# A change to a kernel

A Trainium2 kernel in raw Bass. Each change is traced through the code before it is run; then its result is given, and at the end why.

## The inputs

From the reference program:

~~~python
D_MODEL = 1024
BATCH = 1
SEQ = 256
DEPTH = 1
DEC_BATCH = 8
DEC_SEQ = 1
PAST_LEN = 1024
PAGE_SIZE = 128
GDN_HEADS = 8
GDN_DK = 128
GDN_DV = 128
CONV_WIDTH = 4
GDN_CHUNK = 64
GDN_QK_W = GDN_HEADS * GDN_DK
GDN_V_W = GDN_HEADS * GDN_DV
CONV_DIM = 2 * GDN_QK_W + GDN_V_W
MLA_HEADS = 8
Q_LORA = 512
KV_LORA = 512
QK_NOPE = 128
QK_ROPE = 64
V_HEAD = 128
MLA_V_W = MLA_HEADS * V_HEAD
ROPE_THETA = 10000.0
Q_BLOCK = 128
ATTN_SCALE = (QK_NOPE + QK_ROPE) ** -0.5
N_EXPERTS = 32
TOP_K = 4
D_EXPERT = 1024
SWIGLU_LIMIT = 7.0
SWIGLU_ALPHA = 1.702
EXPERT_BLOCK = 128
NORM_EPS = 1e-6
IN_SIZES = (CONV_DIM, GDN_V_W, GDN_HEADS, GDN_HEADS, Q_LORA, KV_LORA, QK_ROPE, D_MODEL, D_MODEL)
IN_COLS = CONV_DIM + GDN_V_W + 2 * GDN_HEADS + Q_LORA + KV_LORA + QK_ROPE + 2 * D_MODEL
kernel_name = 'hybrid_gdn_mla_moe_adaln_step'
~~~

The reference program's inputs, by name, type and shape:

~~~text
x_prompt: float32 [1, 256, 1024]
x_sample: float32 [8, 1, 1024]
c_prompt: float32 [1, 1024]
c_sample: float32 [8, 1024]
cache_kv: float32 [1, 80, 128, 512]
cache_pe: float32 [1, 80, 128, 64]
state_ssm: float32 [1, 8, 8, 128, 128]
state_conv: float32 [1, 8, 3, 3072]
page_table: int32 [8, 8]
norm_mix_w: float32 [1, 1024]
norm_ffn_w: float32 [1, 1024]
w_ada: float32 [1, 1024, 6144]
b_ada: float32 [1, 6144]
w_in: float32 [1, 1024, 7248]
conv_w: float32 [1, 3072, 4]
A_log: float32 [1, 8]
dt_bias: float32 [1, 8]
gdn_norm_w: float32 [1, 128]
w_o_gdn: float32 [1, 1024, 1024]
q_norm_w: float32 [1, 512]
kv_norm_w: float32 [1, 512]
w_uq: float32 [1, 512, 1536]
w_uk: float32 [1, 8, 512, 128]
w_uv: float32 [1, 8, 512, 128]
w_o_mla: float32 [1, 1024, 1024]
w_out: float32 [1, 1024, 1024]
w_router: float32 [1, 1024, 32]
b_router: float32 [1, 32]
w_gu: float32 [1, 32, 1024, 2048]
b_gu: float32 [1, 32, 2048]
w_dn: float32 [1, 32, 1024, 1024]
b_dn: float32 [1, 32, 1024]
w_ada_final: float32 [1024, 2048]
b_ada_final: float32 [2048]
norm_final_w: float32 [1024]
~~~

## The kernel

This version passes the check below. Parts that the changes do not touch are left out, as marked.

~~~python
from contextlib import ExitStack
import numpy as np
import concourse.bass as bass
from concourse import mybir
F32 = mybir.dt.float32
I32 = mybir.dt.int32
ALU = mybir.AluOpType
ACT = mybir.ActivationFunctionType
AX = mybir.AxisListType.X
AXY = mybir.AxisListType.XY
P = 128
D = 1024
KD = D // P
NPR = 256
NSA = 8
T = NPR + NSA
H = 8
CONVT = 3 * H
# ... lines 19 to 23 left out
ROPE = 64
# ... lines 25 to 27 left out
NE = 32
SLOT = 64
# ... lines 30 to 32 left out
FAR = 1024.0
LEVELS = 7
QK_V = (slice(0, 2 * H), slice(2 * H, 3 * H))
MOD_PRE = 10
# ... lines 37 to 40 left out
MOD_GDN = 3
DECAY_PARTS = ((0, 0, 0, 0, 5, 5, 12), (12, 0, 0, 5, 5, 5, 15))
# ... lines 43 to 48 stand in the diff
C_STR, C_PERM = C_U + P, C_U + 2 * P
C_LEV = C_PERM + P
C_COS = C_LEV + LEVELS * P
C_SIN = C_COS + T
C_NEG = C_SIN + T
C_IOTA = C_NEG + 384
# ... lines 55 to 62 left out
S_NMIX, S_NFFN, S_NFIN = 0, 8, 16
# ... lines 64 to 66 left out
S_DT = S_ALOG + 8
S_BR = S_DT + 8
S_CW = S_BR + NE
S_WSM = S_CW + CONVT * 4
WSM = 16 + ROPE + 32
S_CT = S_WSM + KD * WSM
NSMALL = S_CT + KD * 32
# ... lines 74 to 85 left out
def build_program(nc, t):
    ctx = ExitStack()
    with ctx:
        def sb(name, shape, dt=F32):
            return ctx.enter_context(nc.sbuf_tensor(name, shape, dt))
        def sem(name):
            return ctx.enter_context(nc.semaphore(name))
        ring = [sb(f"ring{i}", [P, CH]) for i in range(RING)]
        con = sb("con_sb", [P, NCONST])
        small = sb("small_sb", [P, NSMALL])
        xT = sb("xT_sb", [P, KD, T])
        hT = sb("hT", [P, KD, T])
        mod = sb("mod", [P, 64, 9])
        regA = sb("regA", [P, CONVT * T])
        regB = sb("regB", [P, H, T])
        samp = regB[:, 0:3, :].rearrange("p a b -> p (a b)")[:, 0:CONVT * 32].rearrange("p (m j b) -> p m j b", m=CONVT, j=4)
        regC = sb("regC", [P, 10240])
        pages_sb = sb("pages_sb", [1, NSA * PAGES], I32)
        banks = ctx.enter_context(nc.psum_tensor("banks", [P, 8, 512], F32))
        bank = [banks[:, i, :] for i in range(8)]
        ident = con[:, C_ID:C_ID + P]
        ones = con[:, C_ONE:C_ONE + P]
        upto = con[:, C_U:C_U + P]
        rankm = con[:, C_LEV:C_LEV + P]
        before = con[:, C_STR:C_STR + P]
# ... lines 111 to 115 left out
        wsm = small[:, S_WSM:S_WSM + KD * WSM].rearrange("p (k c) -> p k c", k=KD)
# ... lines 117 to 119 left out
        def cut(reg, at, *shape):
            n = 1
            for s in shape:
                n *= s
            v = reg[:, at:at + n]
            if len(shape) == 2:
                v = v.rearrange("p (a b) -> p a b", b=shape[1])
            if len(shape) == 3:
                v = v.rearrange("p (a b c) -> p a b c", b=shape[1], c=shape[2])
            return v
# ... lines 130 to 195 left out
        h2tok = cut(regC, 0, 3, KD, P)
        acc = regB
        yout = cut(regC, 0, KD, T)
# ... lines 199 to 205 stand in the diff
        gate = cut(regA, 712, 3, NE)
        maskT = cut(regA, 808, T)
        gateT = cut(regA, 1072, T)
        m1T = cut(regA, 1336, T)
        cntc = cut(regA, 1600, 8)
        ge1 = cut(regA, 1657, NJ1)
        rr = cut(regA, 1706, 3, NJ1)
        gg = cut(regA, 1853, 3, NJ1)
# ... lines 214 to 219 stand in the diff
        upc = cut(regA, 4376, 512)
        sgm = cut(regA, 4888, 512)
        act_ = cut(regA, 5400, 512)
        pick = cut(regA, 5912, SLOT)
        owner = cut(regA, 5976, NJ1)
# ... lines 225 to 227 left out
        ahead_half = hT[:, :, :].rearrange("p k t -> p (k t)")[:, 0:CH // 2]
        ytok = cut(regC, 7512, 512)
        brow = cut(regC, 8100, 2 * 512)
# ... lines 231 to 236 stand in the diff
        ksr = cut(regC, 1024, 2, P)
        vnr = cut(regC, 1280, 2, P)
# ... lines 239 to 244 left out
        modA2 = cut(regC, 9420, KD, 9)
# ... lines 246 to 249 left out
        root_ready = sem("root_ready")
# ... lines 251 to 256 left out
        h_ready = sem("h_ready")
# ... lines 258 to 272 left out
        def stage(name):
            if name not in names:
# ... lines 275 to 283 stand in the diff
            for line, steps in once_steps.items():
                if name in steps:
                    return stage(line), steps.index(name) + 1
# ... lines 287 to 322 left out
        pe_mm = nc.tensor.matmul
# ... lines 324 to 346 left out
        ytok_copied = sem("ytok_copied")
        scattered = sem("scattered")
        acc_added = sem("acc_added")
        moe_line = sem("moe_line")
# ... lines 351 to 356 stand in the diff
        LAST_BANKS = (0, 2, 4, 0)
        last_order = [q + 4 * y for q in range(4) for y in range(2)]
        def number_of_items(eng):
            eng.wait_ge(*once("items_ready"))
# ... lines 361 to 370 left out
        def moe_loads(sp):
# ... lines 372 to 381 left out
            sp.wait_ge(ytok_copied, 1)
# ... lines 383 to 397 left out
            sp.wait_ge(stage("h2_turned"), 6)
# ... lines 399 to 411 left out
            with sp.If(K > NE):
                with sp.Fori(NE, NJ) as j:
                    with sp.If(j < K):
# ... lines 415 to 421 stand in the diff
                               rhs=h2tok[r, i, 4 * y:4 * y + 4, :].rearrange("p k c -> p (k c)"),
                               start=first, stop=(i == 1), skip_group_check=True)
                return mm
# ... lines 425 to 432 left out
            def scatter(j):
                pe.wait_ge(ytok_copied, j + 1)
                pe.wait_ge(selT_copied, j + 1)
                for q in range(4):
# ... lines 437 to 439 left out
                    for y in range(2):
                        r = slice(SLOT * y, SLOT * (y + 1))
# ... lines 442 to 452 stand in the diff
                    if isinstance(j, int) and j == 1 and c == 0:
# ... lines 454 to 478 left out
                for x in range(4):
                    u, y = x // 2, x % 2
                    mm = pe_mm(bank[u][SLOT * y:SLOT * (y + 1), :], lhsT=pick[NE * u:NE * (u + 1), :],
# ... lines 482 to 488 stand in the diff
                    pe.transpose(bank[6][:, P * i:P * (i + 1)], selg[:, i, :, :].rearrange("p a s -> p (a s)"), ident)
                pe_mm(bank[6][:, NPR:T], lhsT=selg[:, 2, :, :].rearrange("p a s -> p (a s)"),
                      rhs=ident[:, SROW], start=True, stop=True).then_inc(selT_turned, 1)
# ... lines 492 to 516 left out
            pe.wait_ge(ytok_copied, K + 1)
# ... lines 518 to 593 left out
        def _(sp):
# ... lines 595 to 608 left out
            for n in range(NCH):
# ... lines 610 to 646 left out
                elif SSM <= n < SSM + 2:
                    sp.dma_start(dst[:, :], t["ssm"][n - SSM, :, :]).then_inc(slot_in[n % RING], 16)
# ... lines 649 to 657 stand in the diff
        def _(pe):
            pe.wait_ge(inputs_in, 64)
            pe.wait_ge(sq_ready, 1)
            for k in range(KD):
                mm = pe_mm(bank[4][:, 0:T], lhsT=ones, rhs=hT[:, k, :], start=(k == 0), stop=(k == KD - 1))
            mm.then_inc(ss_ready, 1)
            def idle_products(b, n):
                for i in range(n):
                    pe_mm(bank[b][:, 0:T], lhsT=ones, rhs=con[:, 0:T], start=True, stop=True)
            def square_sum(b, k, before):
                pe.wait_ge(sq_ready, before + k + 1)
# ... lines 669 to 677 left out
            def turn_mod(i, b, at=0):
                pe.wait_ge(mod_row, i + 1)
                pe.transpose(bank[b][:, at:at + P], mrow[:, i % 2, :], ident).then_inc(mod_turned, 1)
# ... lines 681 to 706 left out
            for m in range(CONVT):
# ... lines 708 to 713 left out
                if m == 2 * H + 4:
                    pe.wait_ge(l2sq, 2 * H)
                    for i in range(2 * H):
                        mm = pe_mm(group_sum(i, slice(0, NPR)), lhsT=row_sum(i // 4, 4), rhs=sqb[:, i, :], start=(i < 4), stop=(i >= 2 * H - 4),
                                   skip_group_check=True)
                    mm.then_inc(l2ss, 1)
                if m == 2 * H + 5:
                    pe.wait_ge(l2sq, 2 * H + 1)
                    for i in range(2 * H):
                        mm = pe_mm(group_sum(i, slice(NPR, T)), lhsT=row_sum(i // 4, 4), rhs=sq_s[:, i, :], start=(i < 4), stop=(i >= 2 * H - 4),
                                   skip_group_check=True)
# ... lines 725 to 774 left out
            for c in range(2):
# ... lines 776 to 817 left out
                first = MOD_PRE + MOD_GDN * c
# ... lines 819 to 949 left out
            for h in range(H):
                mm = pe_mm(bank[3][32 * (h % 4):32 * (h % 4) + 2, 0:T], lhsT=row_sum(h // 4, 2), rhs=oM[:, h, :], start=(h < 4), stop=(h >= 4),
                           skip_group_check=True)
# ... lines 953 to 1071 left out
            for h in range(H + 1):
# ... lines 1073 to 1082 left out
                if h == H - 1:
                    for k in range(LORA):
                        mm = pe_mm(bank[7][0:NSA, k * P:(k + 1) * P], lhsT=latT[:, k, NPR:T], rhs=ident, start=True, stop=True)
                    mm.then_inc(once("ltok_ready")[0], 1)
# ... lines 1087 to 1089 left out
                if h >= 1:
# ... lines 1091 to 1099 left out
                    pe.transpose(w[:, 256:384], mp[j % 2][:, 256:384], ident).then_inc(stage("pa_turned"), 1)
# ... lines 1101 to 1104 left out
                if h >= 1:
                    pe.wait_ge(stage("pa_pcopied"), j + 1)
                    if j >= 2:
                        pe.wait_ge(stage("pa_out"), j - 1)
# ... lines 1109 to 1114 stand in the diff
                    rhs = (oG, hT, hT, oM, yA)[m // 8]
                    weights(pe, n)
# ... lines 1117 to 1119 left out
                    if m == 24:
                        pe.wait_ge(*once("os_copied"))
# ... lines 1122 to 1126 left out
                    for k in range(KD):
                        mm = pe_mm(bank[4 + m % 2][:, 0:T], lhsT=chunk_k(n, m % 4, k), rhs=rhs[:, k, :], start=(k == 0), stop=(k == KD - 1))
# ... lines 1129 to 1134 stand in the diff
                    pe.wait_ge(stage("s_exp"), 1)
                    new_scores(1)
# ... lines 1137 to 1152 left out
                pe_mm(bank[7][0:NSA, 0:P], lhsT=ps_[q][:, 1024:1032], rhs=ident, start=True, stop=True).then_inc(stage("p_turned"), 1)
# ... lines 1154 to 1177 left out
            for g in range(2):
                for k in range(LORA):
                    for j in range(4):
                        h = 4 * g + j
# ... lines 1182 to 1223 stand in the diff
                for k in range(i):
                    pe_mm(out, lhsT=ones[:, 0:rows], rhs=sel[:, k, :], start=(k == 0), stop=False)
                return pe_mm(out, lhsT=rankm[0:rows, 0:rows], rhs=sel[0:rows, i, :], start=(i == 0), stop=True)
# ... lines 1227 to 1242 stand in the diff
                pe_mm(bank[5][0:NE, 0:P], lhsT=sel[:, 0, :], rhs=before, start=True, stop=True)
                pe_mm(bank[5][0:NE, P:NPR], lhsT=sel[:, 0, :], rhs=ones, start=True, stop=False)
                pe_mm(bank[5][0:NE, P:NPR], lhsT=sel[:, 1, :], rhs=before, start=False, stop=True)
                pe_mm(bank[5][0:NE, NPR:T], lhsT=sel[:, 0, :], rhs=ones[:, 0:NSA], start=True, stop=False)
                pe_mm(bank[5][0:NE, NPR:T], lhsT=sel[:, 1, :], rhs=ones[:, 0:NSA], start=False, stop=False)
                pe_mm(bank[5][0:NE, NPR:T], lhsT=last, rhs=before[0:NSA, 0:NSA], start=False, stop=True).then_inc(stage("route"), 1)
                pe.wait_ge(stage("blocks"), 1)
                pe_mm(bank[7][0:NE, 1:2], lhsT=before[0:NE, 0:NE], rhs=cntc[0:NE, 0:1], start=True, stop=True)
                pe_mm(bank[7][0:1, 2:3], lhsT=cntc[0:NE, 0:1], rhs=ones[0:NE, 0:1], start=True, stop=True).then_inc(stage("route"), 1)
            def more_products():
                pe.wait_ge(*once("e1h_ready"))
                pe_mm(bank[7][NE:2 * NE, 32:32 + NX], lhsT=ident[0:NE, 0:NE], rhs=e1h[0:NE, 0:NX], start=True, stop=True)
                pe_mm(bank[7][0:1, 8:8 + NX], lhsT=con[0:NE, C_E:C_E + 1], rhs=e1h[0:NE, 0:NX], start=True, stop=True).then_inc(stage("route"), 1)
                pe.wait_ge(*once("m1_ready"))
                for i, (a, b) in enumerate(tiles):
                    pe_mm(bank[5][tok_tiles[i][1], NX * i:NX * (i + 1)], lhsT=m1T[0:NE, a:b], rhs=e1h[0:NE, 0:NX], start=True, stop=True)
                pe.wait_ge(selT_copied, 1)
# ... lines 1260 to 1266 stand in the diff
            pe.wait_ge(sq_ready, 1 + 2 * KD + 1)
            mm = pe_mm(bank[7][:, 0:KD * NSA].rearrange("p (k b) -> p k b", k=KD), lhsT=ones, rhs=msq2[:, :, NPR:T], start=True, stop=True)
            mm.then_inc(ss_ready, 1)
        @block.scalar
        def _(act):
            line = [0]
            def link(ins):
                line[0] += 1
                ins.then_inc(act_line, 1)
                act.wait_ge(act_line, line[0])
            A = nc.scalar.activation
            act.wait_ge(inputs_in, 64)
            A(hT[:, :, :], xT[:, :, :], ACT.Square).then_inc(sq_ready, 1)
            def modulate_prompt(r, out, sh, A9):
                for k in range(ACT_K):
                    act.wait_ge(stage("normed"), r * NORM_STEPS + 1 + (KD if r == 0 else k + 1))
                    A(out[:, k, 0:NPR], out[:, k, 0:NPR], ACT.Identity, scale=A9[:, k, 0:1], bias=mod[:, sh + k, 0:1]).then_inc(stage("modulated"), 1)
# ... lines 1284 to 1286 left out
            act.wait_ge(*once("upad_zero"))
            root(rsb[:, 0, :], bank[4][:, 0:T], 1.0 / D).then_inc(root_ready, 1)
            def mod_rows(i, b):
# ... lines 1290 to 1292 left out
                A(mrow[:, i % 2, :], bank[b][:, 0:P], ACT.Copy).then_inc(mod_row, 1)
# ... lines 1294 to 1503 left out
            def evacuate(first, last):
                for m in range(first, last):
                    act.wait_ge(stage("out_ready"), m + 1)
                    b = bank[4 + m % 2][:, 0:T]
                    if m < 8:
                        A(yA[:, m, :], b, ACT.Copy).then_inc(stage("out_evac"), 1)
# ... lines 1510 to 1515 left out
            for q in range(2):
# ... lines 1517 to 1525 left out
                A(pT9[0:NSA, :], bank[7][0:NSA, 0:P], ACT.Copy).then_inc(stage("pT_copied"), 1)
                evacuate(16 * q + 4, 16 * q + 8)
                act.wait_ge(stage("ol_ready"), q + 1)
                A(orow[:, :], bank[6][:, :], ACT.Copy).then_inc(stage("orow_copied"), 1)
# ... lines 1530 to 1536 left out
                    evacuate(10, 16)
            act.wait_ge(*once("os_ready"))
# ... lines 1539 to 1562 stand in the diff
                act.wait_ge(stage("x2_ready"), i + 1)
                A(msq2[:, m, 0:NPR], xT[:, m, 0:NPR], ACT.Square).then_inc(sq_ready, 1)
            act.wait_ge(stage("x2_ready"), KD + 1)
# ... lines 1566 to 1575 stand in the diff
            line = [0]
            V = nc.vector
            def link(ins):
                line[0] += 1
                ins.then_inc(dve_line, 1)
                dve.wait_ge(dve_line, line[0])
            def normalised(r, x, out, rs):
                dve.wait_ge(root_ready, (1, 6, 7)[r])
                link(V.reciprocal(rs, rs))
                for k in range(KD):
                    V.tensor_tensor(out[:, k, :], x[:, k, :], rs, ALU.mult).then_inc(stage("normed"), 1)
            def norm_scale(sc, nw, A9):
                V.scalar_tensor_tensor(A9, mod[:, sc:sc + KD, :], 1.0, small[:, nw:nw + KD].unsqueeze(2).to_broadcast([P, KD, 9]),
                                       ALU.add, ALU.mult).then_inc(stage("normed"), 1)
            def modulate_rest(r, out, sh, A9):
                dve.wait_ge(stage("normed"), r * NORM_STEPS + 1 + KD)
                for k in range(ACT_K, KD):
                    V.tensor_scalar(out[:, k, 0:NPR], out[:, k, 0:NPR], A9[:, k, 0:1], mod[:, sh + k, 0:1], ALU.mult, ALU.add).then_inc(stage("normed"), 1)
                link(V.tensor_tensor(out[:, :, NPR:T], out[:, :, NPR:T], A9[:, :, 1:9], ALU.mult))
                dve.wait_ge(stage("normed"), (r + 1) * NORM_STEPS)
                dve.wait_ge(stage("modulated"), (r + 1) * ACT_K)
                V.tensor_tensor(out[:, :, NPR:T], out[:, :, NPR:T], mod[:, sh:sh + KD, 1:9], ALU.add).then_inc(h_ready, 1)
                dve.wait_ge(h_ready, r + 1)
            def norm_mod(r, x, out, sc, sh, nw, rs, A9):
                norm_scale(sc, nw, A9)
                normalised(r, x, out, rs)
                modulate_rest(r, out, sh, A9)
# ... lines 1603 to 1634 left out
                V.tensor_tensor(qkvT[:, r, NPR:T], smt[:, 0, r, :], smt[:, 1, r, :], ALU.mult).then_inc(once(("qk_silu", "v_silu")[part])[0], 1)
# ... lines 1636 to 1691 left out
            V.tensor_copy(cumc[:, :, :], bank[6][:, CUM:CUM + 32].rearrange("p (c e) -> p c e", c=2)).then_inc(once("cum_read")[0], 1)
# ... lines 1693 to 1711 left out
            for c in range(2):
# ... lines 1713 to 1736 left out
                first = MOD_PRE + MOD_GDN * c
# ... lines 1738 to 1877 left out
            for q in range(2):
# ... lines 1879 to 1890 left out
                if q == 0:
                    dve.wait_ge(stage("out_evac"), 8)
                    for m in range(8):
                        dve.wait_ge(stage("gate_sig"), m + 1)
# ... lines 1895 to 1905 stand in the diff
                link(V.scalar_tensor_tensor(xT[:, m, 0:NPR], b[:, 0:NPR], mod[:, 16 + m, 0:1], xT[:, m, 0:NPR], ALU.mult, ALU.add))
# ... lines 1907 to 1953 stand in the diff
                link(V.tensor_reduce(cntc[0:NE, 5:6], ge1[0:NE, 0:5], AX, ALU.add))
                V.tensor_scalar(cntc[0:NE, 0:1], cntc[0:NE, 5:6], -1.0, 0.0, ALU.add, ALU.max).then_inc(stage("blocks"), 1)
                dve.wait_ge(stage("route"), 3)
                link(V.tensor_copy(gateT[0:NE, :], bank[6][0:NE, 0:T]))
                link(V.tensor_copy(selT[0:NE, :], bank[6][0:NE, 0:T]))
                V.tensor_copy(selT[SLOT:SLOT + NE, :], bank[6][SLOT:SLOT + NE, 0:T]).then_inc(selT_copied, 1)
# ... lines 1960 to 1962 left out
                dve.wait_ge(stage("route"), 4)
                link(V.tensor_copy(maskT[0:NE, :], bank[4][0:NE, 0:T]))
                dve.wait_ge(stage("route"), 5)
# ... lines 1966 to 1970 left out
                V.scalar_tensor_tensor(e1h[0:NE, 0:NX], jrow, cntc[0:NE, 2:3], ge1[0:NE, 0:NX], ALU.is_lt, ALU.mult).then_inc(once("e1h_ready")[0], 1)
                V.scalar_tensor_tensor(m1T[0:NE, :], bank[5][0:NE, 0:T], cntc[0:NE, 3:4], maskT[0:NE, :], ALU.add, ALU.mult).then_inc(once("m1_ready")[0], 1)
                dve.wait_ge(stage("route"), 6)
                link(V.tensor_copy(items[0:1, 1 + NE:1 + NJ1], bank[7][0:1, 8:8 + NX]))
                link(V.tensor_copy(owner[NE:2 * NE, NE:NJ1], bank[7][NE:2 * NE, 32:32 + NX]))
                V.tensor_scalar(items[0:1, 0:1], bank[7][0:1, 2:3], float(NE), None, ALU.add).then_inc(once("items_ready")[0], 1)
                dve.wait_ge(stage("route"), 7)
# ... lines 1978 to 1987 left out
                dve.wait_ge(*once("items_ready"))
# ... lines 1989 to 1996 left out
            for q in range(4):
                dve.wait_ge(scattered, K * 4 + (q + 1))
                b = LAST_BANKS[q]
                link(V.tensor_tensor(last_s[:, q, :, :], banks[:, b:b + 2, NPR:T], gate_s[:, q, :, 1:9], ALU.mult))
                for y in range(2):
                    m = q + 4 * y
                    V.scalar_tensor_tensor(xT[:, m, 0:NPR], bank[b + y][:, 0:NPR], mod[:, 40 + m, 0:1], xT[:, m, 0:NPR],
# ... lines 2004 to 2010 stand in the diff
            dve.wait_ge(root_ready, 7)
            link(V.reciprocal(mrs2[:, 0:NPR], mrs2[:, 0:NPR]))
            dve.wait_ge(root_ready, 8)
            link(V.reciprocal(mrs2[:, NPR:T], mrs2[:, NPR:T]))
            for m in range(KD):
                V.scalar_tensor_tensor(yout[:, m, 0:NPR], xT[:, m, 0:NPR], modA2[:, m, 0:1], mrs2[:, 0:NPR],
                                       ALU.mult, ALU.mult).then_inc(stage("normed"), 1)
# ... lines 2018 to 2021 left out
                if m == 2:
                    V.tensor_tensor(y_s, y_s, mod[:, 48:56, 1:9], ALU.add).then_inc(h_ready, 1)
        @block.gpsimd
        def _(pool):
            pool.wait_ge(h_ready, 1)
            pool.wait_ge(silu_done, CONVT)
            pool.wait_ge(*once("v_silu"))
# ... lines 2029 to 2038 left out
            pool.wait_ge(*once("kpe_rot"))
            pool.dma_start(t["o_kpe"], kpeT[0:ROPE, :]).then_inc(stored, 16)
# ... lines 2041 to 2053 left out
def lay_out(i):
    f = np.float32
    def cols(w, c0, n):
# ... lines 2057 to 2077 left out
    con = np.zeros((P, NCONST), f)
# ... lines 2079 to 2104 left out
    small = np.empty((P, NSMALL), f)
# ... lines 2106 to 2165 left out
~~~

## The check

Each version is built for the chip and then run in the instruction-level simulator with its race detector on. The run must end, and the outputs must be finite and agree with the reference within bounds. A version can fail by a data race, a semaphore race, a deadlock, NaN or inf, wrong values, a read of memory that it has not written, or a refusal by the build. The simulator fills memory that was never written with NaN and refuses most reads of bytes that still belong to an earlier tile.

## Change 1, to the kernel above

~~~diff
--- before.py
+++ after.py
@@ -43,6 +43,7 @@
 LX_BANK, P2_BANK, P3_BANK = 4, 6, 0
 ACT_K = 5
 NORM_STEPS = 1 + 2 * KD - ACT_K
+FFN_STEPS = NORM_STEPS + 1 + KD
 C_ID, C_ONE, C_EPS = 0, 128, 256
 C_FIRST = C_EPS + 1
 C_U = C_FIRST
@@ -199,7 +200,6 @@
         lg = cut(regA, 0, 3, NE)
         ex = cut(regA, 96, 3, NE)
         sel = cut(regA, 192, 3, NE)
-        eqm = cut(regA, 288, 3, NE)
         pre = [cut(regA, 384 + 144 * i, 3, 48) for i in range(2)]
         v8 = cut(regA, 672, 3, 8)
         rst = cut(regA, 700, 4, 3)
@@ -214,6 +214,15 @@
         self_ = cut(regA, 2000, 3, SLOT)
         selg = cut(regA, 2192, 3, 2, SLOT)
         selT = cut(regA, 2576, T)
+        shrow = cut(regA, 3864, D)
+        lT = cut(regA, 4888, T)
+        shw = cut(regA, 5400, NE)
+        shl = cut(regA, 5432, 3, NE)
+        stack = cut(regA, 5528, NE)
+        rsc = cut(regA, 5560, 4)
+        sdiag = cut(regA, 5564, NSA + 1)
+        swhich = cut(regA, 5573, NSA + 1)
+        eqm = cut(regA, 5582, 3, 48)
         gtok = cut(regA, 2840, 512)
         hg = cut(regA, 3352, 4, P)
         gmn = cut(regA, 3864, 512)
@@ -231,6 +240,7 @@
         items = sb("items", [1, 64], I32)
         msq2 = cut(regC, 4000, KD, T)
         mrs2 = cut(regC, 9150, T)
+        mrs2x = cut(regC, 9150, T + 1)
         last_s = cut(regC, 9500, 8, NSA).rearrange("p (q y) c -> p q y c", y=2)
         x32 = cut(regC, 0, CONVT, 32)
         krow = cut(regC, 4724, 2, P)
@@ -275,9 +285,9 @@
                 names[name] = sem(name)
             return names[name]
         once_steps = {
-            "pe_steps": ("ab_made", "cum_ready", "oss_turned", "kpe_ready", "kpe_turned", "qlat_ready", "ltok_ready", "os_ready", "os_turned", "logits"),
-            "act_steps": ("qk_sig", "v_sig", "x32_ready", "krow_copied", "kpe_copied", "osr_copied", "os_copied"),
-            "dve_steps": ("upad_zero", "qk_silu", "v_silu", "cum_read", "kpe_rot", "v8_ready", "e1h_ready", "m1_ready", "items_ready"),
+            "pe_steps": ("ab_made", "cum_ready", "oss_turned", "kpe_ready", "kpe_turned", "qlat_ready", "ltok_ready", "os_ready", "shw_ready", "os_turned", "shl_ready", "logits", "cols", "lg_ready"),
+            "act_steps": ("qk_sig", "v_sig", "x32_ready", "krow_copied", "kpe_copied", "osr_copied", "os_copied", "shrow_copied"),
+            "dve_steps": ("upad_zero", "qk_silu", "v_silu", "cum_read", "kpe_rot", "shw_biased", "lT_copied", "sdiag_ready", "rsc_ready", "v8_ready", "e1h_ready", "m1_ready", "items_ready"),
             "pool_steps": ("x32_zero",),
         }
         def once(name):
@@ -351,6 +361,7 @@
         wgu = t["w_gu"].rearrange("e (p k) n -> e p (k n)", p=P)
         wdn = t["w_dn"].rearrange("e (c p r) n -> e c p (r n)", c=2, p=P)
         SROW = slice(64, 64 + NSA)
+        GROW = slice(64, 64 + NSA + 1)
         tok_tiles = ((0, slice(0, P)), (1, slice(0, P)), (2, SROW))
         HALF = D // 2
         SCATTER_BANKS = (6, 2, 4, 6)
@@ -415,7 +426,7 @@
                         e = sp.value_load(items[0:1, bass.ds(j + 1, 1)], min_val=0, max_val=NE - 1)
                         first_chunk(j, e)
                         later_chunks(j, e)
-        def moe_tensor(pe, more_selections, more_products):
+        def moe_tensor(pe, more_gates, more_selections, more_products):
             def gather_tile(i, r, first):
                 for y in range(2):
                     mm = pe_mm(bank[2][SLOT * y:SLOT * (y + 1), :], lhsT=self_[r, i, :],
@@ -442,11 +453,12 @@
                         mm = pe_mm(bank[b + y][:, 0:T], lhsT=ytok[r, P * q:P * (q + 1)], rhs=selT[r, :], start=True, stop=True)
                     mm.then_inc(scattered, 1)
             pe.wait_ge(sel_new, 1)
-            gather_tile(2, SROW, True)
+            gather_tile(2, GROW, True)
             gather_prompt()
-            more_selections()
+            more_gates()
             pe.wait_ge(gtok_copied, 1)
             turn_gathered(0, 4).then_inc(g_turned, 1)
+            more_selections()
             def item(j):
                 pe.wait_ge(hg_ready, j + 1)
                 for c in range(4):
@@ -482,7 +494,7 @@
                                rhs=brow[NE * u:NE * (u + 1), HALF * y:HALF * (y + 1)], start=False, stop=True, skip_group_check=True)
                     if y == 1:
                         mm.then_inc(gu_ready, 1)
-                gather_tile(2, SROW, True)
+                gather_tile(2, GROW, True)
                 gather_prompt()
                 pe.wait_ge(selg_new, j + 1)
                 for i in range(2):
@@ -649,9 +661,9 @@
                 else:
                     sp.dma_start(dst[:, :], t["wpre"][wp_index(n), :, :]).then_inc(slot_in[n % RING], 16)
             moe_loads(sp)
-            sp.wait_ge(h_ready, 3)
+            sp.wait_ge(h_ready, 2)
             for first, last in ((0, 4), (4, 7), (7, KD)):
-                sp.wait_ge(stage("modulated"), 2 * ACT_K + last)
+                sp.wait_ge(stage("modulated"), ACT_K + last)
                 sp.dma_start(t["o_y"][:, first:last, :], yout[:, first:last, :]).then_inc(stage("y_stored"), 16)
             sp.wait_ge(stage("y_stored"), 64)
         @block.tensor
@@ -1109,6 +1121,12 @@
                     o = bank[4 + j % 2]
                     pe_mm(o[:, 0:NPR], lhsT=vtok[:, 0, j * P:(j + 1) * P], rhs=mpT[j % 2][:, 0:NPR], start=True, stop=False)
                     pe_mm(o[:, P:NPR], lhsT=vtok[:, 1, j * P:(j + 1) * P], rhs=mpT[j % 2][:, NPR:384], start=False, stop=True).then_inc(stage("pa_ready"), 1)
+            def logits(y):
+                pe.wait_ge(stage("normed"), NORM_STEPS + 1 + 4 * (y + 1))
+                for g in range(4):
+                    mm = pe_mm(bank[7][NE * g:NE * (g + 1), 0:T], lhsT=wsm[:, 4 * y + g, 16 + ROPE:WSM], rhs=hT[:, 4 * y + g, :],
+                               start=(y == 0), stop=(y == 1), skip_group_check=True)
+                return mm
             def project(first, last):
                 for m in range(first, last):
                     n = (OG, GA, GB, OM, WO)[m // 8] + m % 8 // 4
@@ -1129,6 +1147,13 @@
                     mm.then_inc(stage("out_ready"), 1)
                     if m >= 33:
                         square_sum(6, m - 33, 1)
+                    if m == 27:
+                        pe.wait_ge(*once("shw_biased"))
+                        pe_mm(bank[2][:, 64:64 + NE], lhsT=ones[0:1, :], rhs=shw[0:1, :], start=True, stop=True)
+                        pe_mm(bank[2][0:NSA, 96:96 + NE], lhsT=ident[0:NSA + 1, 1:NSA + 1], rhs=shw[0:NSA + 1, :],
+                              start=True, stop=True).then_inc(once("shl_ready")[0], 1)
+                    if m == 37:
+                        logits(0)
             for q in range(2):
                 bs = range(4 * q, 4 * q + 4)
                 if q == 1:
@@ -1182,42 +1207,54 @@
                         mm = pe_mm(bank[0][32 * j:32 * j + NSA, P * g:P * (g + 1)], lhsT=olat[:, k, h, :], rhs=wv2[:, k, h * P:(h + 1) * P],
                                    start=(k == 0), stop=(k == LORA - 1), skip_group_check=True)
             mm.then_inc(once("os_ready")[0], 1)
+            for k in range(KD):
+                pe_mm(bank[2][0:NSA + 1, 0:NE], lhsT=mod[:, 24 + k, :], rhs=wsm[:, k, 16 + ROPE:WSM], start=(k == 0), stop=(k == KD - 1))
+            for k in range(KD):
+                mm = pe_mm(bank[1 + 2 * (k // 4)][0:NSA + 1, P * (k % 4):P * (k % 4 + 1)], lhsT=mod[:, 24 + k, :], rhs=ident, start=True, stop=True)
+            mm.then_inc(once("shw_ready")[0], 1)
             pe.wait_ge(*once("osr_copied"))
             for g in range(2):
                 mm = pe.transpose(bank[7][:, P * g:P * (g + 1)], osr[:, P * g:P * (g + 1)], ident)
             mm.then_inc(once("os_turned")[0], 1)
             project(24, 40)
+            tiles = ((0, P), (P, NPR), (NPR, T))
+            turned = {(0, 0): 0, (1, 0): 1, (0, 1): 2, (1, 1): 3}
+            def turn_early(i, ks):
+                a, b = tiles[i]
+                for k in ks:
+                    mm = pe_mm(bank[turned[i, 0]][:, k * P:(k + 1) * P], lhsT=hT[:, k, a:b], rhs=ident, start=True, stop=True)
+                return mm
+            def turn_late(i):
+                a, b = tiles[i]
+                for k in range(4):
+                    mm = pe.transpose(bank[turned[i, 1]][:, k * P:(k + 1) * P], hT[:, 4 + k, a:b], ident)
+                return mm
+            turn_early(0, range(4)).then_inc(stage("h2_turned"), 1)
+            turn_early(1, range(2))
             square_sum(6, KD - 1, 1).then_inc(ss_ready, 1)
-            tiles = ((0, P), (P, NPR), (NPR, T))
-            idle_products(3, 9)
-            for k in range(KD):
-                if k < ACT_K:
-                    pe.wait_ge(stage("modulated"), ACT_K + k + 1)
-                else:
-                    pe.wait_ge(stage("normed"), NORM_STEPS + 1 + KD + k - ACT_K + 1)
-                for i in range(2):
-                    pe_mm(bank[5 + i][:, 0:NE], lhsT=hT[:, k, P * i:P * i + P], rhs=wsm[:, k, 16 + ROPE:WSM],
-                          start=(k == 0), stop=(k == KD - 1), skip_group_check=True)
-            pe.wait_ge(h_ready, 2)
-            for k in range(KD):
-                mm = pe_mm(bank[7][0:NSA, 0:NE], lhsT=hT[:, k, NPR:T], rhs=wsm[:, k, 16 + ROPE:WSM],
-                           start=(k == 0), stop=(k == KD - 1), skip_group_check=True)
-            mm.then_inc(once("logits")[0], 1)
-            def turn_tokens(i):
-                a, b = tiles[i]
-                for y in range(2):
-                    q = 2 * i + y
-                    if q >= 4:
-                        pe.wait_ge(stage("h2_copied"), q - 3)
-                    for k in range(4):
-                        if i < 2:
-                            mm = pe.transpose(bank[q % 4][:, k * P:(k + 1) * P], hT[:, 4 * y + k, a:b], ident)
-                        else:
-                            mm = pe_mm(bank[q % 4][SROW, k * P:(k + 1) * P], lhsT=hT[:, 4 * y + k, a:b], rhs=ident, start=True, stop=True)
-                    mm.then_inc(stage("h2_turned"), 1)
-            for i in range(3):
-                turn_tokens(i)
-            idle_products(4, 3)
+            logits(1).then_inc(once("logits")[0], 1)
+            turn_early(1, range(2, 4)).then_inc(stage("h2_turned"), 1)
+            pe.wait_ge(root_ready, 6)
+            for i in range(2):
+                pe_mm(bank[6][:, 396 + i:397 + i], lhsT=mrs2[0:1, P * i:P * (i + 1)], rhs=ones[0:1, 0:1], start=True, stop=True)
+            pe_mm(bank[6][0:NSA, 398:399], lhsT=mrs2[0:1, NPR:T], rhs=ones[0:1, 0:1], start=True, stop=True)
+            pe_mm(bank[6][GROW, 399:400], lhsT=mrs2x[0:1, NPR:T + 1], rhs=ones[0:1, 0:1], start=True, stop=True).then_inc(once("cols")[0], 1)
+            pe.wait_ge(*once("lT_copied"))
+            for i, (a, b) in enumerate(tiles):
+                mm = pe_mm(bank[6][0:b - a, 300 + NE * i:300 + NE * (i + 1)], lhsT=lT[:, a:b], rhs=stack[:, :], start=True, stop=True)
+            mm.then_inc(once("lg_ready")[0], 1)
+            for i in range(2):
+                turn_late(i).then_inc(stage("h2_turned"), 1)
+            pe.wait_ge(*once("sdiag_ready"))
+            pe.wait_ge(*once("shrow_copied"))
+            for y in range(2):
+                b = (4, 7)[y]
+                pe_mm(bank[b][GROW, :], lhsT=sdiag[0:NSA + 1, :], rhs=shrow[0:NSA + 1, 512 * y:512 * (y + 1)], start=True, stop=False,
+                      skip_group_check=True)
+                for k in range(4):
+                    mm = pe_mm(bank[b][SROW, k * P:(k + 1) * P], lhsT=hT[:, 4 * y + k, NPR:T], rhs=ident, start=False, stop=True,
+                               skip_group_check=True)
+                mm.then_inc(stage("h2_turned"), 1)
             pe.wait_ge(stage("sel_ready"), 1)
             last = sel[0:NSA, 2, :]
             def ranks(out, i, rows):
@@ -1227,16 +1264,17 @@
             ranks(bank[5][:, 0:NE], 0, P)
             ranks(bank[5][:, NE:2 * NE], 1, P)
             ranks(bank[5][SROW, 2 * NE:3 * NE], 2, NSA).then_inc(stage("route"), 1)
+            pe.wait_ge(stage("h2_copied"), 6)
             pe_mm(bank[7][0:NE, 0:1], lhsT=sel[:, 0, :], rhs=ones[:, 0:1], start=True, stop=False)
             pe_mm(bank[7][0:NE, 0:1], lhsT=sel[:, 1, :], rhs=ones[:, 0:1], start=False, stop=False)
             pe_mm(bank[7][0:NE, 0:1], lhsT=last, rhs=ones[0:NSA, 0:1], start=False, stop=True).then_inc(stage("route"), 1)
-            pe.wait_ge(stage("sel_ready"), 2)
-            pe.wait_ge(stage("h2_copied"), 6)
-            for i, (a, b) in enumerate(tiles):
-                pe.transpose(bank[6][0:NE, a:b], gate[0:b - a, i, :], ident[0:b - a, 0:b - a])
-                pe_mm(bank[6][SLOT:SLOT + NE, a:b], lhsT=gate[0:b - a, i, :], rhs=ident[0:b - a, 0:b - a], start=True, stop=True,
-                      skip_group_check=True)
-            pe_mm(bank[4][SROW, 0:NE], lhsT=ident[0:NSA, 0:NSA], rhs=gate[0:NSA, 2, :], start=True, stop=True).then_inc(stage("route"), 1)
+            def more_gates():
+                pe.wait_ge(stage("sel_ready"), 2)
+                for i, (a, b) in enumerate(tiles):
+                    pe.transpose(bank[6][0:NE, a:b], gate[0:b - a, i, :], ident[0:b - a, 0:b - a])
+                    pe_mm(bank[6][SLOT:SLOT + NE, a:b], lhsT=gate[0:b - a, i, :], rhs=ident[0:b - a, 0:b - a], start=True, stop=True,
+                          skip_group_check=True)
+                pe_mm(bank[4][SROW, 0:NE], lhsT=ident[0:NSA, 0:NSA], rhs=gate[0:NSA, 2, :], start=True, stop=True).then_inc(stage("route"), 1)
             def more_selections():
                 for i, (a, b) in enumerate(tiles):
                     pe.transpose(bank[4][0:NE, a:b], sel[0:b - a, i, :], ident[0:b - a, 0:b - a])
@@ -1260,7 +1298,7 @@
                 for i, (a, b) in enumerate(tiles):
                     mm = pe_mm(bank[4][tok_tiles[i][1], NX * i:NX * (i + 1)], lhsT=gateT[0:NE, a:b], rhs=e1h[0:NE, 0:NX], start=True, stop=True)
                 mm.then_inc(stage("route"), 1)
-            moe_tensor(pe, more_selections, more_products)
+            moe_tensor(pe, more_gates, more_selections, more_products)
             for i, m in enumerate(last_order):
                 pe.wait_ge(sq_ready, 1 + KD + i + 1)
                 pe_mm(bank[6][:, 0:NPR], lhsT=ones, rhs=msq2[:, m, 0:NPR], start=(i == 0), stop=(i == KD - 1))
@@ -1539,24 +1577,24 @@
             A(osr[:, :], bank[0][:, 0:2 * P], ACT.Copy).then_inc(once("osr_copied")[0], 1)
             act.wait_ge(*once("os_turned"))
             A(oM[:, :, NPR:T], bank[7][:, 0:2 * P].rearrange("p (h b) -> p h b", h=H)[:, :, 0:NSA], ACT.Copy).then_inc(once("os_copied")[0], 1)
+            act.wait_ge(*once("shw_ready"))
+            A(shrow[0:NSA + 1, 0:512], bank[1][0:NSA + 1, :], ACT.Copy)
+            A(shrow[0:NSA + 1, 512:D], bank[3][0:NSA + 1, :], ACT.Copy).then_inc(once("shrow_copied")[0], 1)
             for k in range(KD):
                 act.wait_ge(stage("out_evac"), 17 + k)
                 A(msq2[:, k, :], xT[:, k, :], ACT.Square).then_inc(sq_ready, 1)
             act.wait_ge(ss_ready, 2)
             root(mrs2[:, :], bank[6][:, 0:T], 1.0 / D).then_inc(root_ready, 1)
-            modulate_prompt(1, hT, 24, modA2)
-            def copy_tokens(first, last):
-                for i in range(first, last):
-                    act.wait_ge(stage("h2_turned"), i + 1)
-                    r = slice(0, P) if i < 4 else SROW
-                    A(h2tok[r, i // 2, :, 64 * (i % 2):64 * (i % 2) + 64],
-                      bank[i % 4][r, :].rearrange("p (x k) -> p k x", k=KD), ACT.Copy).then_inc(stage("h2_copied"), 1)
             act.wait_ge(stored, 64)
-            copy_tokens(0, 1)
+            act.wait_ge(*once("rsc_ready"))
+            for n, (i, y, b, r, scale) in enumerate(((0, 0, 0, slice(0, P), 0), (1, 0, 1, slice(0, P), 1), (0, 1, 2, slice(0, P), 0),
+                                                     (1, 1, 3, slice(0, P), 1), (2, 0, 4, GROW, 3), (2, 1, 7, GROW, 3))):
+                act.wait_ge(stage("h2_turned"), n + 1)
+                A(h2tok[r, i, :, 64 * y:64 * y + 64], bank[b][r, :].rearrange("p (x k) -> p k x", k=KD), ACT.Copy,
+                  scale=rsc[r, scale:scale + 1]).then_inc(stage("h2_copied"), 1)
             act.wait_ge(*once("v8_ready"))
             for i in range(3):
                 A(ex[:, i, :], lg[:, i, :], ACT.Exp, bias=rst[:, 0, i:i + 1]).then_inc(stage("route_exp"), 1)
-            copy_tokens(1, 6)
             moe_scalar(act)
             link(root(mrs2[:, 0:1], con[:, C_ONE:C_ONE + 1], 1.0))
             for i, m in enumerate(last_order):
@@ -1566,10 +1604,10 @@
             A(msq2[:, :, NPR:T], xT[:, :, NPR:T], ACT.Square).then_inc(sq_ready, 1)
             act.wait_ge(ss_ready, 3)
             root(mrs2[:, 0:NPR], bank[6][:, 0:NPR], 1.0 / D).then_inc(root_ready, 1)
-            act.wait_ge(stage("normed"), 2 * NORM_STEPS + 2)
+            act.wait_ge(stage("normed"), FFN_STEPS + 2)
             root(mrs2[:, NPR:T], mrs2[:, NPR:T], 1.0 / D).then_inc(root_ready, 1)
             for m in range(KD):
-                act.wait_ge(stage("normed"), 2 * NORM_STEPS + m + 3)
+                act.wait_ge(stage("normed"), FFN_STEPS + m + 3)
                 A(yout[:, m, 0:NPR], yout[:, m, 0:NPR], ACT.Identity, bias=mod[:, 48 + m, 0:1]).then_inc(stage("modulated"), 1)
         @block.vector
         def _(dve):
@@ -1895,11 +1933,27 @@
                         V.tensor_tensor(yA[:, m, :], yA[:, m, :], gsig[:, m % 2, :], ALU.mult).then_inc(stage("gated"), 1)
                         dve.wait_ge(stage("gated"), m + 1)
             dve.wait_ge(stage("gate_sig"), 16)
+            dve.wait_ge(*once("shw_ready"))
+            V.tensor_tensor(shw[0:NSA + 1, :], bank[2][0:NSA + 1, 0:NE], small[0:NSA + 1, S_BR:S_BR + NE], ALU.add).then_inc(once("shw_biased")[0], 1)
+            norm_scale(32, S_NFFN, modA2[:, :, :])
+            link(V.tensor_reduce(stack[:, :], ident.rearrange("p (g e) -> p e g", g=4), AX, ALU.add))
+            link(V.tensor_scalar(swhich[0:NSA + 1, 0:NSA], ident[0:NSA + 1, 1:NSA + 1], ident[0:NSA + 1, 0:1], None, ALU.subtract))
+            link(V.tensor_copy(swhich[0:NSA + 1, NSA:NSA + 1], ident[0:NSA + 1, 0:1]))
+            link(V.memset(mrs2x[:, T:T + 1], 1.0))
+            link(V.scalar_tensor_tensor(rankm, ident, -FAR, before, ALU.mult, ALU.add))
+            slots = con[:, C_IOTA:C_IOTA + SLOT]
+            link(V.tensor_scalar(slots, slots, -FAR, None, ALU.add))
+            for u in range(2):
+                link(V.tensor_copy(owner[NE * u:NE * (u + 1), 0:NE], ident[NE * u:NE * (u + 1), NE * u:NE * (u + 1)]))
+            V.memset(ytok[:, :], 0.0).then_inc(ytok_copied, 1)
             for m in range(8):
                 dve.wait_ge(stage("out_ready"), 25 + m)
                 V.tensor_tensor(gB[:, m, :], bank[4 + m % 2][:, 0:T], gB[:, m, :], ALU.mult).then_inc(stage("out_evac"), 1)
                 dve.wait_ge(stage("out_evac"), 9 + m)
                 V.tensor_tensor(yA[:, m, :], yA[:, m, :], gB[:, m, :], ALU.add).then_inc(stage("merged"), 1)
+            dve.wait_ge(*once("shl_ready"))
+            link(V.tensor_copy(shl[:, 0:2, :], bank[2][:, 64:64 + NE].unsqueeze(1).to_broadcast([P, 2, NE])))
+            link(V.tensor_copy(shl[0:NSA, 2, :], bank[2][0:NSA, 96:96 + NE]))
             for m in range(KD):
                 dve.wait_ge(stage("out_ready"), 33 + m)
                 b = bank[4 + m % 2]
@@ -1907,47 +1961,52 @@
                 link(V.tensor_tensor(mrs2[:, 0:NSA], b[:, NPR:T], mod[:, 16 + m, 1:9], ALU.mult))
                 V.tensor_tensor(xT[:, m, NPR:T], xT[:, m, NPR:T], mrs2[:, 0:NSA], ALU.add).then_inc(stage("out_evac"), 1)
                 dve.wait_ge(stage("out_evac"), 17 + m)
-            V.memset(ytok[:, :], 0.0).then_inc(ytok_copied, 1)
-            norm_mod(1, xT[:, :, :], hT[:, :, :], 32, 24, S_NFFN, mrs2[:, :], modA2[:, :, :])
-            link(V.scalar_tensor_tensor(rankm, ident, -FAR, before, ALU.mult, ALU.add))
-            slots = con[:, C_IOTA:C_IOTA + SLOT]
-            link(V.tensor_scalar(slots, slots, -FAR, None, ALU.add))
-            for u in range(2):
-                link(V.tensor_copy(owner[NE * u:NE * (u + 1), 0:NE], ident[NE * u:NE * (u + 1), NE * u:NE * (u + 1)]))
+                V.tensor_scalar(hT[:, m, 0:NPR], xT[:, m, 0:NPR], modA2[:, m, 0:1], None, ALU.mult)
+                V.tensor_tensor(hT[:, m, NPR:T], xT[:, m, NPR:T], modA2[:, m, 1:9], ALU.mult).then_inc(stage("normed"), 1)
+            dve.wait_ge(*once("logits"))
+            V.tensor_copy(lT[:, :], bank[7][:, 0:T]).then_inc(once("lT_copied")[0], 1)
+            dve.wait_ge(root_ready, 6)
+            V.tensor_tensor(sdiag[0:NSA + 1, :], swhich[0:NSA + 1, :], mrs2x[0:NSA + 1, NPR:T + 1], ALU.mult).then_inc(once("sdiag_ready")[0], 1)
+            dve.wait_ge(*once("cols"))
+            V.reciprocal(rsc[:, 0:2], bank[6][:, 396:398])
+            V.reciprocal(rsc[0:NSA, 2:3], bank[6][0:NSA, 398:399])
+            V.reciprocal(rsc[GROW, 3:4], bank[6][GROW, 399:400]).then_inc(once("rsc_ready")[0], 1)
+            link(V.memset(lg[:, 2, :], 0.0))
+            dve.wait_ge(*once("rsc_ready"))
+            dve.wait_ge(*once("lg_ready"))
+            for i, n in ((0, P), (1, P), (2, NSA)):
+                link(V.scalar_tensor_tensor(lg[0:n, i, :], bank[6][0:n, 300 + NE * i:300 + NE * (i + 1)], rsc[0:n, i:i + 1], shl[0:n, i, :],
+                                            ALU.mult, ALU.add))
+            for i in range(3):
+                link(V.max(v8[:, i, :], lg[:, i, :]))
+            fourth = v8[:, :, 3:4].to_broadcast([P, 3, NE])
+            link(V.tensor_tensor(sel[:, :, :], lg[:, :, :], fourth, ALU.is_gt))
+            link(V.tensor_tensor(eqm[:, :, 16:48], lg[:, :, :], fourth, ALU.is_equal))
+            link(V.tensor_reduce(eqm[:, :, 15], sel[:, :, :], AX, ALU.add))
+            for p_ in pre:
+                link(V.tensor_copy(p_[:, :, 15], eqm[:, :, 15]))
+            a = eqm
+            for i, s in enumerate((1, 2, 4, 8, 16)):
+                b = pre[i % 2]
+                link(V.tensor_tensor(b[:, :, 16:48], a[:, :, 16:48], a[:, :, 16 - s:48 - s], ALU.add))
+                a = b
+            link(V.scalar_tensor_tensor(eqm[:, :, 16:48], a[:, :, 16:48], 4.0, eqm[:, :, 16:48], ALU.is_le, ALU.mult))
+            V.tensor_tensor(sel[:, :, :], sel[:, :, :], eqm[:, :, 16:48], ALU.add).then_inc(stage("sel_ready"), 1)
+            V.tensor_scalar(rst[:, 0, :], v8[:, :, 0], -1.0, None, ALU.mult).then_inc(once("v8_ready")[0], 1)
             link(V.memset(selT[:, :], 0.0))
             link(V.memset(selg[:, 2, :, :], 0.0))
-            link(V.memset(lg[:, :, :], 0.0))
-            for p_ in pre:
-                link(V.memset(p_[:, :, :], 0.0))
-            dve.wait_ge(*once("logits"))
-            br = small[:, S_BR:S_BR + NE]
-            link(V.tensor_tensor(lg[:, 0:2, :], banks[:, 5:7, 0:NE], br.unsqueeze(1).to_broadcast([P, 2, NE]), ALU.add))
-            link(V.tensor_tensor(lg[0:NSA, 2, :], bank[7][0:NSA, 0:NE], br[0:NSA, :], ALU.add))
-            for i in range(3):
-                link(V.max(v8[:, i, :], lg[:, i, :]))
-            V.tensor_scalar(rst[:, 0, :], v8[:, :, 0], -1.0, None, ALU.mult).then_inc(once("v8_ready")[0], 1)
-            fourth = v8[:, :, 3:4].to_broadcast([P, 3, NE])
-            link(V.tensor_tensor(sel[:, :, :], lg[:, :, :], fourth, ALU.is_gt))
-            link(V.tensor_tensor(eqm[:, :, :], lg[:, :, :], fourth, ALU.is_equal))
-            link(V.tensor_reduce(rst[:, 1, :], sel[:, :, :], AX, ALU.add))
-            link(V.tensor_scalar(rst[:, 1, :], rst[:, 1, :], -1.0, 4.0, ALU.mult, ALU.add))
-            link(V.tensor_copy(pre[0][:, :, 16:48], eqm[:, :, :]))
-            for i, s in enumerate((1, 2, 4, 8, 16)):
-                a, b = pre[i % 2], pre[(i + 1) % 2]
-                link(V.tensor_tensor(b[:, :, 16:48], a[:, :, 16:48], a[:, :, 16 - s:48 - s], ALU.add))
-            link(V.tensor_tensor(pre[0][:, :, 16:48], pre[1][:, :, 16:48], rst[:, 1, :].unsqueeze(2).to_broadcast([P, 3, NE]), ALU.is_le))
-            link(V.tensor_tensor(eqm[:, :, :], eqm[:, :, :], pre[0][:, :, 16:48], ALU.mult))
-            V.tensor_tensor(sel[:, :, :], sel[:, :, :], eqm[:, :, :], ALU.add).then_inc(stage("sel_ready"), 1)
-            dve.wait_ge(stage("sel_ready"), 1)
-            dve.wait_ge(stage("route_exp"), 3)
-            link(V.tensor_tensor(ex[:, :, :], ex[:, :, :], sel[:, :, :], ALU.mult))
-            link(V.tensor_reduce(rst[:, 2, :], ex[:, :, :], AX, ALU.add))
-            link(V.reciprocal(rst[:, 3, :], rst[:, 2, :]))
-            V.tensor_tensor(gate[:, :, :], ex[:, :, :], rst[:, 3, :].unsqueeze(2).to_broadcast([P, 3, NE]), ALU.mult).then_inc(stage("sel_ready"), 1)
+            link(V.memset(self_[GROW, 2, :], 1.0))
             dve.wait_ge(stage("route"), 1)
             link(V.tensor_copy(rr[:, 0:2, 0:NE], bank[5][:, 0:2 * NE].rearrange("p (i e) -> p i e", i=2)))
             link(V.tensor_copy(rr[SROW, 2, 0:NE], bank[5][SROW, 2 * NE:3 * NE]))
             def further_blocks():
+                dve.wait_ge(stage("sel_ready"), 1)
+                dve.wait_ge(stage("route_exp"), 3)
+                link(V.tensor_tensor(ex[:, :, :], ex[:, :, :], sel[:, :, :], ALU.mult))
+                link(V.tensor_reduce(rst[:, 2, :], ex[:, :, :], AX, ALU.add))
+                link(V.reciprocal(rst[:, 3, :], rst[:, 2, :]))
+                V.tensor_tensor(gate[:, :, :], ex[:, :, :], rst[:, 3, :].unsqueeze(2).to_broadcast([P, 3, NE]), ALU.mult).then_inc(stage("sel_ready"), 1)
+                dve.wait_ge(stage("sel_ready"), 2)
                 dve.wait_ge(stage("route"), 2)
                 link(V.tensor_copy(cntc[0:NE, 4:5], bank[7][0:NE, 0:1]))
                 link(V.tensor_scalar(ge1[0:NE, 0:5], con[0:NE, C_J64:C_J64 + 5], cntc[0:NE, 4:5], None, ALU.is_le))
@@ -2004,7 +2063,7 @@
                                            ALU.mult, ALU.add).then_inc(stage("x2_ready"), 1)
             V.tensor_tensor(x_s, x_s, last_s[:, :, :, :], ALU.add).then_inc(stage("x2_ready"), 1)
             dve.wait_ge(stage("x2_ready"), KD + 1)
-            dve.wait_ge(stage("normed"), 2 * NORM_STEPS + 1)
+            dve.wait_ge(stage("normed"), FFN_STEPS + 1)
             y_s = yout[:, :, NPR:T]
             dve.wait_ge(ss_ready, 3)
             V.tensor_reduce(mrs2[:, NPR:T], bank[7][:, 0:KD * NSA].rearrange("p (k b) -> p b k", k=KD), AX, ALU.add).then_inc(stage("normed"), 1)
~~~

### Trace

1. The diff in order.
   - Constants: `FFN_STEPS` is added.
   - regA cuts: `eqm` moves from 288 (3x32) to 5582 (3x48). New cuts are `shrow`, `lT`, `shw`, `shl`, `stack`, `rsc`, `sdiag` and `swhich`. `mrs2x` is one column longer than `mrs2`.
   - `once_steps` gains names on PE, ACT and DVE.
   - MoE: `GROW` (64..72) replaces `SROW` in the gathers, and `more_gates` is split out.
   - SP: the final waits become `h_ready` 2 and `modulated` ACT_K + last.
   - PE: `logits(y)` goes to bank 7. Shift products go to banks 1, 2 and 3, turns to banks 0-3, columns and logits to bank 6, and sample rows to banks 4 and 7.
   - ACT: copies `shrow`, drops `modulate_prompt`, and scales the h2 copies by `rsc`.
   - DVE: setup moves earlier, `hT` is scaled per m, and the routing prefix sum is rewritten. The memsets of `pre` and of all of `lg` go. The gate computation moves into `further_blocks`.

2. Counts on `normed`. NORM_STEPS = 1 + 16 - 5 = 12. `norm_scale` brings it to 13, and the eight `hT` writes bring it to 21 = FFN_STEPS. `logits(0)` waits for 12 + 1 + 4 = 17, which is m = 3. `logits(1)` waits for 21. At m = 37 PE has already issued out_ready 38 and DVE needs only out_ready 36 to reach 17, so no cycle forms. Later waits at 22 and 23 need one unseen increment and the `tensor_reduce` increment, as before with the base changed from 24 to 21. `modulated` loses its second group of 5 and `h_ready` loses one; the SP waits are lowered by the same amounts.

3. Order in `once_steps`. PE issues shw_ready, os_turned, shl_ready (m = 27), logits, cols, lg_ready. The tuple puts "shw_ready" after "os_ready" and the rest in that order. DVE issues shw_biased, lT_copied, sdiag_ready, rsc_ready, v8_ready, which matches. ACT issues os_copied, then shrow_copied, which matches.

4. Can PE and DVE wait on each other around m = 27? DVE writes `shw` after shw_ready, which PE posts before `project(24, 40)`. PE then waits for shw_biased, which precedes the m loop on DVE. After m = 27 `project` goes on, and DVE meets shl_ready after out_ready 32. No cycle.

5. Bank reuse.
   - Bank 7 in `logits(0)`: the m = 24 wait on os_copied covers the ACT read.
   - Bank 0: `turn_early(0)` follows the osr_copied wait.
   - Bank 1: the ACT read for `shrow` precedes the msq2 squares, and earlier `square_sum` calls wait on those squares before `turn_early(1, ...)`.
   - Bank 2: columns 64..127 are written after shw_biased. `turn_late(0)` follows lT_copied, which follows the `shl` reads on DVE.
   - Bank 6: columns 396..399 are written after root_ready 6, so `root` has finished reading. Columns 300..395 end where 396 begins, and all of it is in one bank of 512. ACT does not read bank 6 then, and DVE reads `cols` under its wait. DVE's `rsc` reads of bank 6 could meet PE's writes of columns 300..395: PE posts "cols", then waits for lT_copied, which DVE posted before those reads. So are those reads ordered against the lg products? DVE's three reciprocals wait only on "cols", and PE's products wait only on lT_copied, already met. Addresses are disjoint, but bank and quadrants are the same. The Trainium skill's PSUM page says that a TensorE write beside a VectorE read of one bank and quadrant raises a collision even at disjoint columns. Nothing printed orders the pair, so a bank conflict stays possible if the check models collisions by bank.

6. Does the passing code show bank overlap being tolerated? Before the change, `more_products` writes bank 7 columns 32.. and 8.. and posts route 6. Then it waits only for m1_ready and selT_copied, both earlier, and writes banks 5 and 4, while DVE reads bank 7. Those are different banks, so it gives no evidence. The point stays open as a possible fault.

7. Algebra of the shift. `swhich` row 0 is -1 in columns 0..7 and 1 in column 8; row p has 1 at p - 1. Multiplied by the roots and later by `rsc` column 3, row j becomes shift(j+1) - shift(0), and row 72 becomes shift(0). `self_[GROW]` is filled with 1.0, so row 72 adds shift(0) to every slot. `mrs2x` column T is 1.0, so row 72 divides by 1. The sum is right, and `shl` does the same for the router.

8. `lg[:, 2, :]` is zeroed and rows 0..7 are then filled. `lg[:, 0:2]` is fully written from bank 6. No gap there.

9. Prefix sum. The old code did `for p_ in pre: link(V.memset(p_[:, :, :], 0.0))`. The diff removes it, and the added memsets cover `mrs2x`, `ytok`, `lg[:, 2]` and `self_` only. The new writes to `pre` are column 15 (the count) and 16:48. Trips, with `b = pre[i % 2]`:
   - s = 1: a = `eqm`, reads 15:47. Column 15 was written. Fine.
   - s = 2: a = pre[0], reads 14:46. Column 14 was not written.
   - s = 4: a = pre[1], reads 12:44. Columns 12..14 were not written.
   - s = 8: a = pre[0], reads 8:40. Columns 8..14 were not written.
   - s = 16: a = pre[1], reads 0:32. Columns 0..14 were not written.

10. Are those columns zero anyway? `pre` is at regA 384 and 528, inside the 24 x 264 region that earlier held conv and attention tensors. No printed line zeroes it. The lines that place the last owner are left out, but the passing code cleared it right before use. Leftovers are therefore expected to be finite activations.

11. Effect. For a normal token three entries are greater than the fourth and one is equal, so for a fourth expert below 31 the clean prefix is exactly 3 + 1 = 4, and `a <= 4.0` keeps it. Stale terms reach experts 0..15. At s = 2, column 16 gains old column 14; at s = 16, columns 16..30 gain old columns 0..14. Any positive total makes the value exceed 4, so `eqm` becomes 0 and the token keeps three experts with renormalised gates. Negative totals do no harm. Many tokens whose fourth expert is below 16 thus lose it, and the output differs by a whole expert's share.

12. Weighing. The uncleared `pre` columns are met on every schedule and produce finite wrong routing. If the bytes were never written the read of them would be refused, but regA is a reused region, so that is less likely. The bank 6 overlap of step 5 is schedule dependent and less certain. The forecast is wrong values.

Verdict before the run: it gives wrong values (chance of passing: 8 in 100).

### Result

The version failed with a data race.

~~~text
PsumBankConflict: PSUM bank conflict (core 0): DVE READ(banks) and the earlier PE WRITE(banks) both use PSUM bank 6, partitions 0-31, and nothing orders them: the earlier instruction is PE instruction #2572 and engine DVE is only synchronized with PE instructions through #2570.
Prior Instruction I-4750 :  PE Matmult out=[dt.float32@banks_set+3404:[[4096, 128], [1, 32]]] in=[dt.float32@regA_set+5528:[[6336, 128], [1, 32]], dt.float32@regA_set+5016:[[6336, 128], [1, 128]]] start_tensor_calc=True stop_tensor_calc=True tile_size=(128, 128) tile_position=(0, 0) 
Current Instruction I-7393 : DVE Reciprocal wait:S[pe_steps]>=13 out=[dt.float32@regA_set+5560:[[6336, 128], [1, 2]]] in=[dt.float32@banks_set+3468:[[4096, 128], [1, 2]]] 
~~~

## Trying a fix

Step 5 found this: PE #2572 writes bank 6 from column 300 (offset 3404) after `lT_copied`, while the DVE reciprocal reads column 396 (3468), ordered only through #2570. PE must wait for `rsc_ready`. Step 9's uncleared `pre` columns 0..14 need zeros too.

~~~diff
--- before.py
+++ after.py
@@ -1240,5 +1240,5 @@
             pe_mm(bank[6][0:NSA, 398:399], lhsT=mrs2[0:1, NPR:T], rhs=ones[0:1, 0:1], start=True, stop=True)
             pe_mm(bank[6][GROW, 399:400], lhsT=mrs2x[0:1, NPR:T + 1], rhs=ones[0:1, 0:1], start=True, stop=True).then_inc(once("cols")[0], 1)
-            pe.wait_ge(*once("lT_copied"))
+            pe.wait_ge(*once("rsc_ready"))
             for i, (a, b) in enumerate(tiles):
                 mm = pe_mm(bank[6][0:b - a, 300 + NE * i:300 + NE * (i + 1)], lhsT=lT[:, a:b], rhs=stack[:, :], start=True, stop=True)
@@ -1985,4 +1985,5 @@
             link(V.tensor_reduce(eqm[:, :, 15], sel[:, :, :], AX, ALU.add))
             for p_ in pre:
+                link(V.memset(p_[:, :, 0:15], 0.0))
                 link(V.tensor_copy(p_[:, :, 15], eqm[:, :, 15]))
             a = eqm
~~~

`rsc_ready` is posted by the last reciprocal and is a later count of `dve_steps` than `lT_copied`, so it covers both. DVE reaches it with only `cols` and root_ready 6, both available before the PE wait, so no cycle forms. The memsets make every column read by the prefix sum written. The remaining risk lies in later parts that the first run never reached, chiefly the moved `more_selections` beside left-out waits. Chance of passing: 80 in 100.

The patched version passed the check.

The run confirms that both patched places pass together; no run had the uncleared `pre` columns without the bank conflict, so their own effect is not shown, and the patched version was not run on a chip. The new wait cures the conflict and gives up the overlap of the `lg` products with the reciprocals. Moving those products to a bank that no other engine is using would also remove the conflict. One number is wrong: "from column 300 (offset 3404)". 3404 - 6*512 = 332, the product for i = 1.

## Why change 1 failed

The deciding rule is in the Trainium skill's PSUM page: two engines on one bank and quadrant need an order, even at disjoint columns. Before the change, DVE read the logits in banks 5 and 6 after `logits`, and PE wrote bank 6 again only after sel_ready 2, which follows those reads.

The second rule is that a shifted prefix sum needs a known, intended value in every padding column that it reads. Before the change all of them had to be zero, and `link(V.memset(p_[:, :, :], 0.0))` supplied that; after it column 15 holds the count to be added, and columns 0..14 must be zero.

On a chip, the page reports `PSUM_COLLISION` and mostly wrong data for colliding reads. How often these short accesses would coincide is not run.

The trace in hindsight. Step 5 found this pair, the engines and the missing order. Step 12 went wrong: it called the overlap "schedule dependent and less certain" and ranked it below the `pre` fault. The check looks for accesses that nothing orders, so missing synchronisation suffices, and `V.reciprocal(rsc[:, 0:2], ...)` stands before the prefix loop in program order. Step 5's proviso, "if the check models collisions by bank", and step 6's search for tolerance left open a pair that the cited page already calls a fault.

Step 11 is too narrow. Stale data that enters column 16 at s = 2 moves to column 20 at s = 4 and past column 31 at s = 16, so experts above 15 are reachable too.

The patched version clears columns 0..14 of `pre` and passes. No run had the uncleared columns without the bank conflict, so their own effect is not run.

To carry over. When a change puts new matmul outputs into free columns of a PSUM bank that another engine still reads, check for a semaphore ordering that read against the write by bank and quadrant, and rank an unordered pair as a sure race report.
